# A change to a kernel

A Trainium2 kernel in raw Bass. Each change is traced through the code before it is run; then its result is given, and at the end why.

## The inputs

From the reference program:

~~~python
D_MODEL = 1024
BATCH = 1
SEQ = 256
DEPTH = 2
N_META = 16
NORM_EPS = 1e-6
RWKV_HEADS = 8
RWKV_HEAD_DIM = 64
RWKV_WIDTH = RWKV_HEADS * RWKV_HEAD_DIM
LORA_W = 64
LORA_A = 64
LORA_G = 128
RWKV_IN = 3 * RWKV_WIDTH + LORA_W + LORA_A + LORA_G
GN_EPS = 64e-5
LRU_BLOCKS = 8
LRU_BLOCK = 64
LRU_WIDTH = LRU_BLOCKS * LRU_BLOCK
CONV_WIDTH = 4
LRU_C = 8.0
EVEN_IN = RWKV_IN + 2 * LRU_WIDTH
EVEN_MIX = RWKV_WIDTH + LRU_WIDTH
GLA_HEADS = 4
GLA_DK = 128
GLA_DV = 256
GLA_KEY_WIDTH = GLA_HEADS * GLA_DK
GLA_VAL_WIDTH = GLA_HEADS * GLA_DV
GLA_LORA = 16
GLA_TAU = 16.0
GLA_CHUNK = 64
ODD_IN = 2 * GLA_KEY_WIDTH + 2 * GLA_VAL_WIDTH + GLA_LORA
N_GROUPS = 4
EXPERTS_PER_GROUP = 8
N_EXPERTS = N_GROUPS * EXPERTS_PER_GROUP
TOP_K = 2
EXPERT_FF = 256
N_EVEN = (DEPTH + 1) // 2
N_ODD = DEPTH // 2
kernel_name = 'hybrid_rwkv7_rglru_gla_hmoe'
~~~

The reference program's inputs, by name, type and shape:

~~~text
x: float32 [1, 256, 1024]
meta: float32 [16, 1024]
e_norm: float32 [1, 1024]
e_w_in: float32 [1, 1024, 2816]
e_mu: float32 [1, 1792]
e_decay0: float32 [1, 512]
e_decay_up: float32 [1, 64, 512]
e_iclr0: float32 [1, 512]
e_iclr_up: float32 [1, 64, 512]
e_gate_up: float32 [1, 128, 512]
e_k_k: float32 [1, 512]
e_k_a: float32 [1, 512]
e_r_k: float32 [1, 512]
e_ln_g: float32 [1, 512]
e_ln_b: float32 [1, 512]
e_conv_w: float32 [1, 4, 512]
e_conv_b: float32 [1, 512]
e_lru_wa: float32 [1, 8, 64, 64]
e_lru_ba: float32 [1, 512]
e_lru_wx: float32 [1, 8, 64, 64]
e_lru_bx: float32 [1, 512]
e_lru_lambda: float32 [1, 512]
e_w_out: float32 [1, 1024, 1024]
o_norm: float32 [1, 1024]
o_w_in: float32 [1, 1024, 3088]
o_g_up: float32 [1, 16, 512]
o_g_b: float32 [1, 512]
o_head_gain: float32 [1, 1024]
o_w_out: float32 [1, 1024, 1024]
m_norm: float32 [2, 1024]
m_w_group: float32 [2, 1024, 4]
m_b_group: float32 [2, 4]
m_w_router: float32 [2, 1024, 32]
m_b_router: float32 [2, 32]
m_w_gate: float32 [2, 32, 1024, 256]
m_w_up: float32 [2, 32, 1024, 256]
m_w_down: float32 [2, 32, 256, 1024]
final_norm: float32 [1024]
~~~

## The kernel

This version passes the check below. Parts that the changes do not touch are left out, as marked.

~~~python
from contextlib import ExitStack
import concourse.bass as bass
from concourse import mybir
ALU = mybir.AluOpType
ACT = mybir.ActivationFunctionType
AXX = mybir.AxisListType.X
F32 = mybir.dt.float32
BF16 = mybir.dt.bfloat16
I32 = mybir.dt.int32
U32 = mybir.dt.uint32
P = 128
D = 1024
KD = D // P
META = 16
SEQ = 256
T = META + SEQ
L = 64
NC = 5
TP = NC * L
PAD = TP - T
EPS = 1e-6
GN_EPS = 64e-5
E_IN = 2816
O_IN = 3088
NE = 32
NG = 4
FF = 256
NQ = NE // 4
NU = 3 * NQ
CAP = 32
OVSTEPS = 6
MAXOV = 17
SLAB = 4 * TP
TILES = [(META, P), (META + P, P), (0, META)]
PV = {}
_at = 0
for _name, _rows in (("mu", 14), ("decay0", 4), ("iclr0", 4), ("k_k", 4), ("k_a", 4), ("r_k", 4), ("ln_g", 4),
                     ("ln_b", 4), ("conv_w", 16), ("conv_b", 4), ("ba", 4), ("bx", 4), ("lam", 4), ("g_b", 4),
                     ("gain", 8)):
    PV[_name] = _at
    _at += _rows
NPV = _at
UNIT_SLOT = [0, 1, 2, 3] * 3 + [1, 2, 3, 0, 1, 2, 0, 3, 1, 0, 2, 3]
UNIT_PREV = [max([v for v in range(u) if UNIT_SLOT[v] == UNIT_SLOT[u]], default=None) for u in range(NU)]
UNIT_TURN = [sum(UNIT_SLOT[v] == UNIT_SLOT[u] for v in range(u)) for u in range(NU)]
UNITS_A_SLOT = NU // 4
OV_UNIT = 8
OV_NEXT = 15
O_GROUPS = [(2048, 16), (0, 256), (256, 256), (512, 256), (768, 256)] + [(1024 + 256 * i, 256) for i in range(4)] \
    + [(2064 + 256 * i, 256) for i in range(4)]
O_UNITS = [1, 2, 2, 2, 2, 3, 3, 3, 3, 2, 2, 2, 2]
E_TILES = [14, 15, 16, 17, 18, 19, 20, 21, 12, 13, 4, 5, 6, 7, 0, 1, 2, 3, 8, 9, 10, 11]
def program(nc, a, out, y_dram):
    ctx = ExitStack()
    with ctx:
        def sb(name, shape, dt=F32):
            return ctx.enter_context(nc.sbuf_tensor(name, shape, dt))
        def sem(name):
            return ctx.enter_context(nc.semaphore(name))
        ps = ctx.enter_context(nc.psum_tensor("ps", [P, 8, 512], F32))
        M = sb("M", [P, 45312])
        H = sb("H", [P, 3, D])
        W = M[:, 10240:10240 + 21 * SLAB]
        ident = sb("ident", [P, P])
        ones = sb("ones", [P, P])
        onesbd = sb("onesbd", [P, P])
        id64 = sb("id64", [P, 64])
        before = sb("before", [P, P])
# ... lines 69 to 73 left out
        gnT = sb("gnT", [P, 4, KD])
# ... lines 75 to 81 left out
        BI = sb("BI", [P, 2, NG + NE])
# ... lines 83 to 88 left out
        def arr(first, *dims):
            n = 1
            for d in dims:
                n *= d
            v = W[:, first * SLAB:first * SLAB + n]
            names = " ".join("abcdef"[:len(dims)])
            return v.rearrange(f"p ({names}) -> p {names}", **{"abcdef"[i]: d for i, d in enumerate(dims)}) \
                if len(dims) > 1 else v
        block = ctx.enter_context(nc.Block())
        S = {}
        def s(name):
            if name not in S:
                S[name] = sem(name)
            return S[name]
        xnE = arr(19, KD, T)
        rT, kT, vT, aT, LW, CUM, EX, KK, KM = (arr(i, 4, TP) for i in (0, 1, 2, 3, 17, 18, 6, 7, 8))
        AR = arr(9, 4, NC, 2, L)
        Kt, Bt, BV, GT = (arr(i, 4, TP) for i in (11, 12, 13, 14))
        mixT = arr(15, 8, T)
        MA = arr(19, NC, 4, 2, L)
        MB = arr(17, NC, 4, 2, L)
        CT = arr(1, NC, 4, L)
        X, XT, YY = (arr(i, NC, 4, L) for i in (3, 4, 5))
        Vtk, Ktk, Btk = (arr(i, NC, 4, L) for i in (6, 7, 8))
        RH = W[:, 2 * SLAB:2 * SLAB + 256].rearrange("p (j v) -> p j v", j=4)
        nSA = W[:, 2 * SLAB + 256:2 * SLAB + 512].rearrange("p (j v) -> p j v", j=4)
        oT = arr(11, 4, TP)
        ST = W[:, 12 * SLAB:12 * SLAB + 256].rearrange("p (j v) -> p j v", j=4)
        STn = W[:, 12 * SLAB + 256:12 * SLAB + 512].rearrange("p (j v) -> p j v", j=4)
        raw = W[:, 4 * SLAB:4 * SLAB + 4 * 273].rearrange("p (s t) -> p s t", s=4)
        WA, GD, DT = (W[:, 5 * SLAB + i * T:5 * SLAB + (i + 1) * T] for i in range(3))
# ... lines 120 to 124 left out
        gnr = W[0:32, 14 * SLAB + 1152:14 * SLAB + 1280]
# ... lines 126 to 135 left out
        EB = arr(18, 4, TP)
        PT = arr(14, 3, 4, L)
# ... lines 138 to 140 left out
        SG = [arr(i, 4, FF) for i in (17, 18, 19, 20, 8)]
# ... lines 142 to 145 left out
        PLACE = {1: (0, 0), 2: (0, 1), 3: (1, 0), 4: (1, 1), 0: (2, 0)}
        slots = [M[:, b:b + 8192].rearrange("p (e w) -> p e w", e=4) for b in (0, 8192, 16384, 37120)]
        gu_w = [x.rearrange("p e (k f) -> p e k f", k=KD) for x in slots]
        dn_w = [x.rearrange("p e (k d) -> p e k d", k=2) for x in slots]
        ov_gu_w = M[:, 0:4096].rearrange("p (x k f) -> p x k f", x=2, k=KD)
        ov_dn_w = M[:, 4096:6144].rearrange("p (k d) -> p k d", k=2)
        def at(first, *dims):
            n = 1
            for d in dims:
                n *= d
            v = M[:, first:first + n]
            names = " ".join("abcd"[:len(dims)])
            return v.rearrange(f"p ({names}) -> p {names}", **{"abcd"[i]: d for i, d in enumerate(dims)}) \
                if len(dims) > 1 else v
        xn = at(24576, 3, KD, P)
        R = at(27648, 3, P)
        RW = [at(28032 + 384 * i, 3, P) for i in range(2)]
# ... lines 163 to 166 left out
        sil, hid, hidT = at(33664 + 128, FF), at(33920 + 128, FF), at(34176 + 128, 2, P)
        RT = [at(34560 + T * i, T) for i in range(2)]
        free = [35104]
        def rt(*dims):
            n = 1
            for d in dims:
                n *= d
            v = at(free[0], *dims)
            free[0] += n
            assert free[0] <= 37120
            return v
        LG = rt(3, NG + NE)
# ... lines 179 to 183 left out
        AA, WT, RM = (rt(3, NE) for _ in range(3))
# ... lines 185 to 189 left out
        RBC = [slice(272, 400), slice(272, 400), slice(272, 288)]
        TOK = [slice(16, 16 + P), slice(16 + P, T), slice(0, META)]
        @block.sync
        def _(sp):
# ... lines 194 to 200 left out
            def load_w(g):
                if g >= 5:
                    sp.wait_ge(s("proj_done"), 2 * (g - 4))
                c0 = E_TILES[2 * g] * P
                sp.dma_start(wring[:, g % 5], w_in[:, :, c0:c0 + 2 * P]).then_inc(s(f"ld_w{g % 5}"), 16)
# ... lines 206 to 239 left out
            def experts(y):
                gate, up = (a[key][y].rearrange("e (p k) f -> p e (k f)", k=KD) for key in ("m_w_gate", "m_w_up"))
                down = a["m_w_down"][y].rearrange("e (p k) d -> p e (k d)", k=2)
                for u in range(NU):
                    q, kind = divmod(u, 3)
                    j = UNIT_SLOT[u]
                    if u == 0:
                        if y == 0:
                            sp.wait_ge(s("proj_done"), 22)
                        else:
                            sp.wait_ge(s("oproj"), sum(O_UNITS))
                    elif u == 1:
                        sp.wait_ge(s("mix_ready"), y + 1)
                    elif u == 3:
                        sp.wait_ge(s("res_done"), 5 if y == 0 else 9)
                    elif u == OV_NEXT:
                        sp.wait_ge(s("ov_fin"), y + 1)
                    elif u >= 4:
                        sp.wait_ge(s("unit_done"), NU * y + UNIT_PREV[u] + 1)
                    src = (gate, up, down)[kind]
                    for h in range(2):
                        sp.dma_start(slots[j][:, 2 * h:2 * h + 2, :], src[:, 4 * q + 2 * h:4 * q + 2 * h + 2, :]) \
                            .then_inc(s(f"ld_s{j}"), 16)
                    if u == 11:
                        sp.wait_ge(s("unit_done"), NU * y + OV_UNIT + 1)
                        sp.wait_ge(s("npass"), y + 1)
                        passes = sp.value_load(np_i[0:1, y:y + 1], min_val=1, max_val=MAXOV)
                        extra[y + 1] = passes - 1
                        with sp.If(passes > 1):
                            with sp.Fori(1, passes) as i1:
                                i = i1 + extra[y] if y else i1
                                sp.wait_ge(s("ov_cur"), i)
                                sp.wait_ge(s("ov_free"), i)
                                sp.sem_inc(s("ov_go"), 1)
                                e = sp.value_load(ecur[0:1, y:y + 1], min_val=0, max_val=NE - 1)
                                sp.dma_start(M[:, 0:2048], gate[:, bass.ds(e, 1), :].rearrange("p a w -> p (a w)")) \
                                    .then_inc(s("ld_ov"), 16)
                                sp.dma_start(M[:, 2048:4096], up[:, bass.ds(e, 1), :].rearrange("p a w -> p (a w)")) \
                                    .then_inc(s("ld_ov"), 16)
                                sp.dma_start(M[:, 4096:6144], down[:, bass.ds(e, 1), :].rearrange("p a w -> p (a w)")) \
                                    .then_inc(s("ld_ov"), 16)
            experts(0)
            w_o = a["o_w_in"][0].rearrange("(k p) c -> p k c", k=KD)
            for g, (c0, w) in enumerate(O_GROUPS):
                if g == 0:
                    sp.wait_ge(s("unit_done"), NU - 2)
                if g == 5:
                    sp.wait_ge(s("unit_done"), NU)
                    sp.dma_start(wout, a["o_w_out"][0].rearrange("(k p) d -> p k d", p=P)).then_inc(s("ld_wout"), 16)
                if g >= 5:
                    sp.wait_ge(s("oproj"), sum(O_UNITS[:g - 4]))
                sp.dma_start(wring[:, g % 5, :, 0:w], w_o[:, :, c0:c0 + w]).then_inc(s(f"ld_w{g % 5}"), 16)
            experts(1)
            sp.wait_ge(s("unit_done"), 2 * NU - 2)
            sp.dma_start(fnb, a["final_norm"].rearrange("(o d) -> o d", o=1).broadcast_to([P, D])).then_inc(s("ld_fn"), 16)
            for n in range(2):
# ... lines 296 to 299 left out
        def _(act):
            extra = {0: 0}
            n_link = [0]
            def link(ins):
                n_link[0] += 1
                ins.then_inc(s("act_chain"), 1)
                act.wait_ge(s("act_chain"), n_link[0])
            n_warm = [0]
            def warm_up(func):
                n_warm[0] += 1
                nc.scalar.activation(warm[:, n_warm[0] - 1:n_warm[0]], epsb[:, 0:1], func)
            for n, v in enumerate((a["e_norm"], a["o_norm"], a["m_norm"][0:1, :], a["m_norm"][1:2, :])):
                act.dma_start(gnr[KD * n:KD * n + KD, :], v.rearrange("o (k c) -> (o k) c", c=P)).then_inc(s("ld_gn"), 16)
            act.wait_ge(s("eps_set"), 1)
            warm_up(ACT.Sqrt)
            def root(i, n, tmp):
                cnt = TILES[n][1]
                link(nc.scalar.activation(tmp[0:cnt, n], H[0:cnt, n, :], ACT.Square, accum_out=ss[0:cnt, i, n:n + 1]))
                nc.scalar.activation(rs[:, i, n:n + 1], ss[:, i, n:n + 1], ACT.Sqrt, bias=epsb[:, 0:1], scale=1.0 / D) \
                    .then_inc(s("sqr"), 1)
            def entry(y):
                for n in (2, 0, 1) if y else (0, 1, 2):
                    if y == 0:
                        act.wait_ge(s(f"ld_x{n}"), 16)
                    else:
                        act.wait_ge(s("acc"), 35 + (3, 5, 1)[n])
                    root(2 * y, n, junk)
                for i, n in enumerate((2, 0, 1) if y else (0, 1, 2)):
                    act.wait_ge(s("rb_done"), 3 * y + i + 1)
                    nc.scalar.activation(rsB[:, TOK[n]], ps[:, 5 + n, RBC[n]], ACT.Copy).then_inc(s("rb_set"), 1)
# ... lines 330 to 348 left out
            def aux(u, *ins_of):
                act.wait_ge(s("aux_done"), u + 1)
                nc.scalar.activation(*ins_of[:3], **ins_of[3]).then_inc(s("aux_evac"), 1)
# ... lines 352 to 432 left out
            def experts(y):
# ... lines 434 to 453 left out
                def normed(n):
                    nc.scalar.activation(xn[:, n], H[:, n, :].rearrange("p (d k) -> p k d", k=KD), ACT.Copy,
                                         scale=rs[:, 1 + 2 * y, n:n + 1]).then_inc(s("xn_set"), 1)
# ... lines 457 to 466 left out
                for q in range(NQ):
# ... lines 468 to 472 left out
                    act.wait_ge(s("ht_done"), n + 1)
                    nc.scalar.activation(hidT, ps[:, 0, FF:2 * FF].rearrange("p (k t) -> p k t", k=2), ACT.Copy).then_inc(s("hte"), 1)
                    act.wait_ge(s("dn_done"), 2 * n + 1)
                    nc.scalar.activation(yst[q % 2][:, 0:512], ps[:, 4, :], ACT.Copy).then_inc(s("ya"), 1)
                    if q == 3:
# ... lines 478 to 556 left out
        def _(pool):
            n_link = [0]
            def link(ins):
                n_link[0] += 1
                ins.then_inc(s("pool_chain"), 1)
                pool.wait_ge(s("pool_chain"), n_link[0])
            def keep(dst, src, pattern, base, mult=1, op=ALU.is_ge):
                link(pool.affine_select(out=dst, in_=src, pattern=pattern, compare_op=op, fill=0.0, base=base,
                                        channel_multiplier=mult))
# ... lines 566 to 570 left out
            for h in range(2):
# ... lines 572 to 574 left out
                keep(m_ar[r, 0, :], ones[r, 0:64], [[1, L]], -1, mult=-1)
                keep(m_ar[r, 1, :], ones[r, 0:64], [[1, L]], 0, mult=-1)
            link(pool.memset(m_lev[:, :, :], 0.0))
            for h in range(2):
                r = slice(64 * h, 64 * h + 64)
                for lev in range(6):
                    m = 1 << lev
                    nb = L // (2 * m)
                    dst = m_lev[r, lev, :].rearrange("p (b x r) -> p b x r", x=2, r=m)[:, :, 1, :]
                    one = ones[r, 0:nb * m].rearrange("p (b r) -> p b r", r=m)
                    keep(dst, one, [[-2 * m, nb], [0, m]], 0)
                    keep(dst, dst, [[2 * m, nb], [0, m]], m - 1, mult=-1)
            pool.iota(iota[:, :], [[1, P]], base=0, channel_multiplier=0, allow_small_or_imprecise_dtypes=True)
            for i in range(8):
                last = pool.memset(rev[:, i:i + 1], float(8 - i))
            link(last)
            pool.sem_inc(s("consts"), 1)
        @block.tensor
        def _(pe):
            extra = {0: 0}
            pe.sem_inc(s("ov_free"), 1)
            pe.sem_inc(s("ov_gu"), 1)
            pe.sem_inc(s("ov_d"), 1)
            pe.wait_ge(s("consts"), 1)
            pe.wait_ge(s("ld_gn"), 64)
            pe.transpose(ps[:, 7, 288:320], gnr, ident[0:32, 0:32]).then_inc(s("gn_tr"), 1)
            def turned(n, ks):
                for k in ks:
                    if n < 2:
                        pe.transpose(ps[:, k, TOK[n]], H[:, n, k * P:(k + 1) * P], ident[:, :])
                    else:
                        pe.matmul(ps[:, k, TOK[n]], H[:, n, k * P:(k + 1) * P], ident[:, 0:META], start=True, stop=True)
            def spread(y, order):
                for i, n in enumerate(order):
                    pe.wait_ge(s("diag"), 3 * y + i + 1)
                    cnt = TILES[n][1]
                    pe.matmul(ps[:, 5 + n, RBC[n]], ones[:, :], diag[:, P * n:P * n + cnt], start=True, stop=True) \
                        .then_inc(s("rb_done"), 1)
            def normed(y, k):
                pe.wait_ge(s("xn"), KD * y + k + 1)
            for n in range(3):
                pe.wait_ge(s(f"ld_x{n}"), 16)
                if n == 0:
                    turned(n, range(7))
                    pe.wait_ge(s("gn_set"), 1)
                    turned(n, range(7, KD))
                else:
                    turned(n, range(KD))
            spread(0, (0, 1, 2))
            def proj(n):
                if n >= 4:
                    pe.wait_ge(s("proj_evac"), n - 3)
                if n % 2 == 0:
                    g = n // 2
                    pe.wait_ge(s(f"ld_w{g % 5}"), 16 * (g // 5 + 1))
                for k in range(KD):
                    if n == 0:
                        normed(0, k)
                    ins = pe.matmul(ps[:, n % 4, 0:T], wring[:, (n // 2) % 5, k, (n % 2) * P:(n % 2) * P + P],
                                    xnE[:, k], start=(k == 0), stop=(k == KD - 1))
                ins.then_inc(s("proj_done"), 1)
            def aux(u, *pairs, n=T):
                if u >= 4:
                    pe.wait_ge(s("aux_evac"), u - 3)
                for out_rows, lhs, rhs in pairs:
                    ins = pe.matmul(ps[out_rows, 4 + u % 4, 0:n], lhs, rhs, start=True, stop=True)
                ins.then_inc(s("aux_done"), 1)
            full = slice(0, P)
            proj(0)
            proj(1)
            pe.wait_ge(s("ld_pv"), 240)
            pe.transpose(ps[:, 6, 288:288 + NPV], pvr[0:NPV, :], ident[0:NPV, 0:NPV]).then_inc(s("pv_tr"), 1)
            for n in range(2, 10):
                proj(n)
# ... lines 649 to 677 left out
            for c in range(NC):
# ... lines 679 to 683 left out
                HALF = (slice(0, 64), slice(64, P))
# ... lines 685 to 701 left out
            def couple_x(n):
                c = n % NC
                pe.wait_ge(s("x_set"), n + 1)
                if n >= 2:
                    pe.wait_ge(s("y_evac"), n - 1)
                for j in range(4):
                    for h in range(2):
                        r = slice(64 * h, 64 * h + 64)
                        ins = pe.matmul(ps[r, 4 + n % 2, j * L:(j + 1) * L], CT[r, c, j], X[r, c, j],
                                        start=True, stop=True)
                ins.then_inc(s("y_done"), 1)
# ... lines 713 to 729 left out
            for c in range(NC):
                t = slice(c * L, (c + 1) * L)
                pe.wait_ge(s("st_set"), c + 1)
                def heads(bank, *terms, js=range(4)):
                    for j in js:
                        for i, (lhs, rhs) in enumerate(terms):
                            for h in range(2):
                                r = slice(64 * h, 64 * h + 64)
                                ins = pe.matmul(ps[r, bank, j * L:(j + 1) * L], lhs(r, j), rhs(r, j),
                                                start=(i == 0), stop=(i == len(terms) - 1))
                    return ins
# ... lines 741 to 756 left out
            pe.wait_ge(s("o_add"), NC)
            for j in range(4):
                aux(28 + j, (full, onesbd[:, :], oT[:, j, PAD:TP]))
            for j in range(4):
                pe.wait_ge(s("o_sq"), j + 1)
                aux(32 + j, (full, onesbd[:, :], X.rearrange("p c j t -> p (c j t)").rearrange(
                    "p (j t) -> p j t", j=4)[:, j, PAD:TP]))
            def out_proj(y):
                pe.wait_ge(s("ld_wout"), 16 * (y + 1))
                pe.wait_ge(s("mix_ready"), y + 1)
                if y == 0:
                    for k in range(8):
                        for g in range(4):
                            ins = pe.matmul(ps[32 * g:32 * g + META, 4, 0:256], mixT[:, k, TOK[2]],
                                            wout[:, k, 256 * g:256 * g + 256], start=(k == 0), stop=(k == 7))
                    ins.then_inc(s("res_done"), 1)
                def half(n, hf):
                    for k in range(8):
                        ins = pe.matmul(ps[:, 2 * n + hf, :], mixT[:, k, TOK[n]], wout[:, k, 512 * hf:512 * hf + 512],
                                        start=(k == 0), stop=(k == 7))
                    ins.then_inc(s("res_done"), 1)
                def turned(n, ks, bank):
                    for k in ks:
                        ins = pe.transpose(ps[:, bank, (k % 4) * P:(k % 4) * P + P], H[:, n, k * P:(k + 1) * P], ident[:, :])
                    ins.then_inc(s("hr_tr"), 1)
                def logits(n):
                    cnt = TILES[n][1]
                    for k in range(KD):
                        ins = pe.matmul(ps[0:cnt, 2 if n == 1 else 4, n * 36:n * 36 + 36], hrT[:, k, TOK[n]], wrc[:, k, :],
                                        start=(k == 0), stop=(k == KD - 1))
                    return ins
                h0 = 5 * y
                half(0, 0)
                half(0, 1)
                half(1, 0)
                pe.wait_ge(s("h_res"), h0 + 3 - y)
                turned(0, range(0, 4), 5)
                turned(0, range(4, 8), 6)
                if y == 0:
                    for k in range(KD):
                        ins = pe.matmul(ps[:, 1, k * META:(k + 1) * META], H[:, 2, k * P:(k + 1) * P], ident[:, 0:META],
                                        start=True, stop=True)
                    ins.then_inc(s("hr_tr"), 1)
                half(1, 1)
                pe.wait_ge(s("h_res"), h0 + 4 - y)
                turned(1, range(0, 4), 7)
                pe.wait_ge(s("wrc_set"), y + 1)
                pe.wait_ge(s("hr_act"), 1 + 3 * y)
                pe.wait_ge(s("hr_dve"), 1 + 2 * y)
                ins = logits(0)
                if y == 0:
                    pe.wait_ge(s("hr_act"), 2)
                    ins = logits(2)
                ins.then_inc(s("lg_done"), 1)
                pe.wait_ge(s("h_res"), h0 + 5 - y)
                turned(1, range(4, 8), 0)
                pe.wait_ge(s("hr_act"), (3, 5)[y])
                pe.wait_ge(s("hr_dve"), 2 + 2 * y)
                logits(1).then_inc(s("lg_done"), 1)
            def experts(y):
                nt = 3 - y
                units = ([] if y else [(2, 0)]) + [(0, 0), (0, 1), (1, 0), (1, 1)]
                nu = len(units)
                acc0 = 40 * y
                pe.wait_ge(s("A_set"), y + 1)
                terms = [[(before, 0)], [(ones, 0), (before, 1)]]
                if nt == 3:
                    terms.append([(ones, 0), (ones, 1), (before, 2)])
                for n, t in enumerate(terms):
                    for i, (lhs, x) in enumerate(t):
                        c = TILES[x][1]
                        pe.matmul(ps[:, 7, n * NE:(n + 1) * NE], lhs[0:c, :], AA[0:c, x], start=(i == 0), stop=(i == len(t) - 1))
                for x in range(nt):
                    c = TILES[x][1]
                    ins = pe.matmul(ps[:, 7, 96:96 + NE], ones[0:c, :], AA[0:c, x], start=(x == 0), stop=(x == nt - 1))
                ins.then_inc(s("rk_done"), 1)
                def gather():
                    for k in range(KD):
                        for n in range(nt):
                            ins = pe.matmul(ps[:, 1 + k // 4, (k % 4) * P:(k % 4) * P + P], xn[:, n, k, :], R[:, n, :],
                                            start=(n == 0), stop=(n == nt - 1))
                    return ins
                def turn_back(rw):
                    for n in range(nt):
                        ins = pe.matmul(ps[:, 6, TOK[n]], rw[:, n, :], ident[:, 0:TILES[n][1]], start=True, stop=True)
                    return ins
                def combine(j, rt_, ys):
                    n, hf = units[j]
                    bank = 6 + j % 2
                    if n < 2:
                        return pe.matmul(ps[:, bank, :], rt_[:, TOK[n]], ys[:, 512 * hf:512 * hf + 512], start=True, stop=True)
                    for g in range(4):
                        ins = pe.matmul(ps[32 * g:32 * g + META, bank, 0:256], rt_[:, TOK[n]], ys[:, 256 * g:256 * g + 256],
                                        start=True, stop=True)
                    return ins
                def combined(q):
                    n = NQ * y + q
                    pe.wait_ge(s("ya"), n + 1)
                    pe.wait_ge(s("yd"), n + 1)
                    pe.wait_ge(s("rt_set"), n + 1)
                    for j in range(nu):
                        if j >= 2:
                            pe.wait_ge(s("acc"), acc0 + nu * q + j - 1)
                        combine(j, RT[q % 2], yst[q % 2]).then_inc(s("cb"), 1)
                def loaded(u):
                    pe.wait_ge(s(f"ld_s{UNIT_SLOT[u]}"), 32 * (UNITS_A_SLOT * y + UNIT_TURN[u] + 1))
                def half_gu(u, q, x):
                    for k in range(KD):
                        for e in range(4):
                            ins = pe.matmul(ps[32 * e:32 * e + 32, 3 * x, 0:FF], xgT[q % 2][:, k, 32 * e:32 * e + 32],
                                            gu_w[UNIT_SLOT[u]][:, e, k, :], start=(k == 0), stop=(k == KD - 1))
                    ins.then_inc(s("gate_done" if x == 0 else "up_done"), 1)
                    pe.wait_ge(s("gate_done" if x == 0 else "up_done"), NQ * y + q + 1)
                    pe.sem_inc(s("unit_done"), 1)
                pe.wait_ge(s("xn_set"), (3, 5)[y])
                pe.wait_ge(s("R_set"), NQ * y + 1)
                gather().then_inc(s("g_done"), 1)
                for q in range(NQ):
                    n = NQ * y + q
                    pe.wait_ge(s("xg_set"), n + 1)
                    loaded(3 * q)
                    half_gu(3 * q, q, 0)
                    if q:
                        combined(q - 1)
                    loaded(3 * q + 1)
                    half_gu(3 * q + 1, q, 1)
                    pe.wait_ge(s("RW_set"), n + 1)
                    if n:
                        pe.wait_ge(s("acc"), acc0 + nu * q)
                    turn_back(RW[q % 2]).then_inc(s("rt_done"), 1)
                    if q < NQ - 1:
                        pe.wait_ge(s("R_set"), n + 2)
                        gather().then_inc(s("g_done"), 1)
                    pe.wait_ge(s("hid"), n + 1)
                    for k in range(2):
                        ins = pe.transpose(ps[:, 0, FF + k * P:FF + (k + 1) * P], hid[:, k::2], ident[:, :])
                    ins.then_inc(s("ht_done"), 1)
                    pe.wait_ge(s("hte"), n + 1)
                    u = 3 * q + 2
                    loaded(u)
                    for hf in range(2):
                        for k in range(2):
                            for e in range(4):
                                r = slice(32 * e, 32 * e + 32)
                                ins = pe.matmul(ps[r, 4 + hf, :], hidT[:, k, r], dn_w[UNIT_SLOT[u]][:, e, k, 512 * hf:512 * hf + 512],
                                                start=(k == 0), stop=(k == 1))
                        ins.then_inc(s("dn_done"), 1)
                    pe.wait_ge(s("dn_done"), 2 * n + 2)
                    pe.sem_inc(s("unit_done"), 1)
                    if q == 3:
                        pe.wait_ge(s("npass"), y + 1)
                        passes = pe.value_load(np_i[0:1, y:y + 1], min_val=1, max_val=MAXOV)
                        extra[y + 1] = passes - 1
                        with pe.If(passes > 1):
                            pe.wait_ge(s("xg_set"), n + 2)
                            pe.wait_ge(s("ya"), n + 1)
# ... lines 913 to 961 left out
            def decayed_rows():
                pe.wait_ge(s("kd_set"), 1)
                pe.wait_ge(s("gx_evac"), 4)
                for h in range(4):
                    for c in range(NC):
                        sl, half = PLACE[c]
                        ins = pe.matmul(ps[64 * half:64 * half + 64, 4 + sl, h * P:(h + 1) * P],
                                        KDc[:, h, c * L:(c + 1) * L], ident[:, :], start=True, stop=True)
                ins.then_inc(s("kdt_done"), 1)
# ... lines 971 to 1058 left out
        def _(v):
            extra = {0: 0}
            n_link = [0]
            def link(ins):
                n_link[0] += 1
                ins.then_inc(s("dve_chain"), 1)
                v.wait_ge(s("dve_chain"), n_link[0])
            def col(name, j):
                return pv[:, PV[name] + j:PV[name] + j + 1]
# ... lines 1068 to 1076 left out
            def invert(i, n):
                n_rec[0] += 1
                v.wait_ge(s("sqr"), n_rec[0])
                v.reciprocal(rs[:, i, n:n + 1], rs[:, i, n:n + 1]).then_inc(s("rec"), 1)
                v.wait_ge(s("rec"), n_rec[0])
            def entry(y, dst):
                for n in (2, 0, 1) if y else (0, 1, 2):
                    invert(2 * y, n)
                    cnt = TILES[n][1]
                    v.tensor_scalar(diag[:, 128 * n:128 * n + cnt], ident[:, 0:cnt], rs[:, 2 * y, n:n + 1], None, ALU.mult) \
                        .then_inc(s("diag"), 1)
                v.wait_ge(s("rb_set"), 3 * y + 3)
                for k in range(KD):
                    stt(out=dst[:, k], in0=ps[:, k, 0:T], scalar=gnT[:, y, k:k + 1], in1=rsB, op0=ALU.mult, op1=ALU.mult) \
                        .then_inc(s("xn"), 1)
            v.wait_ge(s("gn_tr"), 1)
            v.tensor_copy(gnT[:, :, :].rearrange("p n k -> p (n k)"),
                          ps[:, 7, 288:320]).then_inc(s("gn_set"), 1)
            v.wait_ge(s("consts"), 1)
            entry(0, xnE)
            v.memset(xb[:, :, 0:3], 0.0)
            v.memset(raw[:, :, 0:1], 0.0)
            for x in (rT, kT, vT, aT, EX):
                if x is not EX:
                    v.memset(x[:, :, 0:PAD], 0.0)
            v.memset(reset[:, :], 1.0)
            link(v.memset(EX[:, :, 0:PAD], 0.0))
# ... lines 1104 to 1136 left out
            def shift(i, dst, m):
                v.wait_ge(s("proj_evac"), 9 + i)
                q = raw[:, i % 4]
                link(tt(DT, q[:, 0:T], q[:, 1:T + 1], ALU.subtract))
                stt(out=dst, in0=DT, scalar=col("mu", m), in1=q[:, 1:T + 1], op0=ALU.mult, op1=ALU.add) \
                    .then_inc(s("shifted"), 1)
                v.wait_ge(s("shifted"), i + 1)
# ... lines 1144 to 1173 left out
            def ch(x):
                return x.rearrange("p j (c t) -> p (j c) t", t=L)
# ... lines 1176 to 1201 left out
            def over(m, n):
                return m[:, None, :].to_broadcast([P, n, m.shape[-1]]) if len(m.shape) == 2 else None
# ... lines 1204 to 1213 left out
            def wide(m):
                return m.unsqueeze(1).to_broadcast([P, 4 * NC, L])
# ... lines 1216 to 1218 left out
            def couple(lev, c):
                return tt(CT[:, c], MA[:, c, :, 0], m_lev[:, lev].unsqueeze(1).to_broadcast([P, 4, L]), ALU.mult)
# ... lines 1221 to 1236 left out
            for c in range(NC):
# ... lines 1238 to 1240 left out
                v.wait_ge(s("o_done"), c + 1)
                tt(ST, STn, dlast[:, :, c:c + 1].to_broadcast([P, 4, L]), ALU.mult).then_inc(s("st_set"), 1)
                v.wait_ge(s("o_evac"), c + 1)
                v.wait_ge(s("osa_done"), c + 1)
                oc = oT[:, :, c * L:(c + 1) * L]
                tt(oc, oc, ps[:, 4, 0:256].rearrange("p (j t) -> p j t", j=4), ALU.add).then_inc(s("o_add"), 1)
            oq = X.rearrange("p c j t -> p (c j t)").rearrange("p (j t) -> p j t", j=4)
            mean, root = LW, CUM
            for j in range(4):
                v.wait_ge(s("aux_evac"), 29 + j)
                v.wait_ge(s("o_add"), NC)
                link(tt(oT[:, j, PAD:TP], oT[:, j, PAD:TP], mean[:, j, 0:T], ALU.subtract))
                tt(oq[:, j, PAD:TP], oT[:, j, PAD:TP], oT[:, j, PAD:TP], ALU.mult).then_inc(s("o_sq"), 1)
            for j in range(4):
                v.wait_ge(s("aux_evac"), 33 + j)
                link(v.reciprocal(root[:, j, 0:T], root[:, j, 0:T]))
                link(tt(oT[:, j, PAD:TP], oT[:, j, PAD:TP], root[:, j, 0:T], ALU.mult))
                link(v.tensor_scalar(oT[:, j, PAD:TP], oT[:, j, PAD:TP], col("ln_g", j), col("ln_b", j), ALU.mult, ALU.add))
                link(tt(oT[:, j, PAD:TP], oT[:, j, PAD:TP], BV[:, j, PAD:TP], ALU.add))
                ins = tt(mixT[:, j], oT[:, j, PAD:TP], GT[:, j, PAD:TP], ALU.mult)
            ins.then_inc(s("mix_ready"), 1)
            def experts(y):
                nt = 3 - y
                h0 = 5 * y
                ri = 1 + 2 * y
                v.wait_ge(s("ld_wr"), 160)
                tt(wrc[:, :, :], wrr[:, y], gnT[:, 2 + y].unsqueeze(2).to_broadcast([P, KD, NG + NE]), ALU.mult).then_inc(s("wrc_set"), 1)
                link(v.memset(LG, 0.0))
                def res_add(m, n, hf):
                    v.wait_ge(s("res_done"), h0 + m)
                    c = slice(512 * hf, 512 * hf + 512)
                    tt(H[:, n, c], H[:, n, c], ps[:, 2 * n + hf, :], ALU.add).then_inc(s("h_res"), 1)
                if y == 0:
                    v.wait_ge(s("res_done"), 1)
                    for g in range(4):
                        c = slice(256 * g, 256 * g + 256)
                        ins = tt(H[0:META, 2, c], H[0:META, 2, c], ps[32 * g:32 * g + META, 4, 0:256], ALU.add)
                    ins.then_inc(s("h_res"), 1)
# ... lines 1279 to 1297 left out
                def wide3(x, n):
                    return x[:, t_].unsqueeze(2).to_broadcast([P, nt, n])
                def first_max(dst, src, top, n, tmp):
                    link(tt(tmp[:, t_], src, wide3(top, n), ALU.is_equal))
                    link(tt(tmp[:, t_], tmp[:, t_], rev[:, 8 - n:].unsqueeze(1).to_broadcast([P, nt, n]), ALU.mult))
                    link(v.tensor_reduce(gsum[:, t_], tmp[:, t_], AXX, ALU.max))
                    link(tt(dst[:, t_], tmp[:, t_], wide3(gsum, n), ALU.is_equal))
# ... lines 1305 to 1307 left out
                def groups(x):
                    return x[:, t_].unsqueeze(3).to_broadcast([P, nt, NG, 8])
                def inner(x):
                    return x[:, t_].unsqueeze(2).to_broadcast([P, nt, NG, 8])
# ... lines 1312 to 1338 left out
                def by_slot(x):
                    return x[:, t_].rearrange("p t (e c) -> p t e c", e=4)
                def onehot(q):
                    if NQ * y + q:
                        v.wait_ge(s("RW_set"), NQ * y + q)
                    tt(by_slot(R), iota[:, 0:CAP].unsqueeze(1).unsqueeze(1).to_broadcast([P, nt, 4, CAP]),
                       RM[:, t_, 4 * q:4 * q + 4].unsqueeze(3).to_broadcast([P, nt, 4, CAP]), ALU.is_equal).then_inc(s("R_set"), 1)
                    v.wait_ge(s("R_set"), NQ * y + q + 1)
                    tt(by_slot(RW[q % 2]), by_slot(R), WT[:, t_, 4 * q:4 * q + 4].unsqueeze(3).to_broadcast([P, nt, 4, CAP]),
                       ALU.mult).then_inc(s("RW_set"), 1)
                def gathered(q):
                    for b in range(2):
                        ins = tt(xgT[q % 2][:, 4 * b:4 * b + 4], ps[:, 1 + b, :].rearrange("p (k t) -> p k t", k=4),
                                 gm[:, y, 4 * b:4 * b + 4].unsqueeze(2).to_broadcast([P, 4, P]), ALU.mult)
                    return ins
# ... lines 1354 to 1356 left out
                def accumulate(j):
                    n, hf = units[j]
                    if n < 2:
                        c = slice(512 * hf, 512 * hf + 512)
                        return tt(H[:, n, c], H[:, n, c], ps[:, 6 + j % 2, :], ALU.add)
                    for g in range(4):
                        c = slice(256 * g, 256 * g + 256)
                        ins = tt(H[0:META, 2, c], H[0:META, 2, c], ps[32 * g:32 * g + META, 6 + j % 2, 0:256], ALU.add)
                    return ins
                def accumulated(q):
                    for j in range(nu):
                        v.wait_ge(s("cb"), acc0 + nu * q + j + 1)
                        accumulate(j).then_inc(s("acc"), 1)
                onehot(0)
                v.wait_ge(s("g_done"), NQ * y + 1)
                gathered(0).then_inc(s("xg_set"), 1)
                for q in range(NQ):
# ... lines 1374 to 1398 left out
                    if q < NQ - 1:
                        v.wait_ge(s("g_done"), n + 2)
                        gathered(q + 1).then_inc(s("xg_set"), 1)
                    v.wait_ge(s("dn_done"), 2 * n + 2)
                    v.tensor_copy(yst[q % 2][:, 512:1024], ps[:, 5, :]).then_inc(s("yd"), 1)
                    if q == 3:
# ... lines 1405 to 1411 left out
                                def step(ins):
                                    n_step[0] += 1
                                    ins.then_inc(s("ov_v"), 1)
                                    v.wait_ge(s("ov_v"), i * OVSTEPS + n_step[0])
# ... lines 1416 to 1466 left out
            def halves(x, m):
                return flat(x).rearrange("p (b x r) -> p b x r", x=2, r=m)
            def level_in(i):
                m = L >> (i + 1)
                nb = SLAB // (2 * m)
                e, c = halves((EB, EA)[i % 2], m), halves(CU, m)
                ref = c[:, :, 0, m - 1:m].to_broadcast([P, nb, m])
                tt(e[:, :, 0], ref, c[:, :, 0], ALU.subtract)
                tt(e[:, :, 1], c[:, :, 1], ref, ALU.subtract).then_inc(s("lev_in"), 1)
# ... lines 1476 to 1511 left out
            for x in range(8):
                ins = v.tensor_scalar(rr[:, x], rr[:, x], col("gain", x), None, ALU.mult)
            link(ins)
            for h in range(4):
                v.wait_ge(s("og_rs"), h + 1)
                link(v.reciprocal(LA[:, h, 0:T], LA[:, h, 0:T]))
                for x in range(2):
                    link(tt(rr[:, 2 * h + x], rr[:, 2 * h + x], LA[:, h, 0:T], ALU.mult))
                    ins = tt(mixT[:, 2 * h + x], oG[:, 2 * h + x, PAD:TP], rr[:, 2 * h + x], ALU.mult)
            ins.then_inc(s("mix_ready"), 1)
            experts(1)
            v.wait_ge(s("ld_fn"), 16)
            for n in range(2):
                invert(4, n)
                stt(out=H[:, n, :], in0=H[:, n, :], scalar=rs[:, 4, n:n + 1], in1=fnb, op0=ALU.mult, op1=ALU.mult) \
                    .then_inc(s("out_set"), 1)
_INS = ['x', 'meta', 'e_norm', 'e_w_in', 'e_mu', 'e_decay0', 'e_decay_up', 'e_iclr0', 'e_iclr_up', 'e_gate_up', 'e_k_k',
        'e_k_a', 'e_r_k', 'e_ln_g', 'e_ln_b', 'e_conv_w', 'e_conv_b', 'e_lru_wa', 'e_lru_ba', 'e_lru_wx', 'e_lru_bx',
        'e_lru_lambda', 'e_w_out', 'o_norm', 'o_w_in', 'o_g_up', 'o_g_b', 'o_head_gain', 'o_w_out', 'm_norm',
        'm_w_group', 'm_b_group', 'm_w_router', 'm_b_router', 'm_w_gate', 'm_w_up', 'm_w_down', 'final_norm']
def kernel(**inputs):
# ... lines 1533 to 1537 left out
    for name in _INS:
        x = _np.ascontiguousarray(inputs[name])
        arrays[f"in_{name}_dram"] = x
        args[name] = nc.dram_tensor(f"in_{name}_dram", x.shape, mybir.dt.from_np(x.dtype), kind="ExternalInput").ap()
    out = nc.dram_tensor("out_0_dram", (1, SEQ, D), F32, kind="ExternalOutput").ap()
    y_rows = nc.dram_tensor("y_rows", (2 * T, D), F32).ap()
# ... lines 1544 to 1547 left out
~~~

## The check

Each version is built for the chip and then run in the instruction-level simulator with its race detector on. The run must end, and the outputs must be finite and agree with the reference within bounds. A version can fail by a data race, a semaphore race, a deadlock, NaN or inf, wrong values, a read of memory that it has not written, or a refusal by the build. The simulator fills memory that was never written with NaN and refuses most reads of bytes that still belong to an earlier tile.

## Change 1, to the kernel above

~~~diff
--- before.py
+++ after.py
@@ -43,7 +43,7 @@
 UNIT_SLOT = [0, 1, 2, 3] * 3 + [1, 2, 3, 0, 1, 2, 0, 3, 1, 0, 2, 3]
 UNIT_PREV = [max([v for v in range(u) if UNIT_SLOT[v] == UNIT_SLOT[u]], default=None) for u in range(NU)]
 UNIT_TURN = [sum(UNIT_SLOT[v] == UNIT_SLOT[u] for v in range(u)) for u in range(NU)]
-UNITS_A_SLOT = NU // 4
+UNITS_A_SLOT = [UNIT_SLOT[:NU - 1].count(j) for j in range(4)]
 OV_UNIT = 8
 OV_NEXT = 15
 O_GROUPS = [(2048, 16), (0, 256), (256, 256), (512, 256), (768, 256)] + [(1024 + 256 * i, 256) for i in range(4)] \
@@ -249,7 +249,7 @@
                         else:
                             sp.wait_ge(s("oproj"), sum(O_UNITS))
                     elif u == 1:
-                        sp.wait_ge(s("mix_ready"), y + 1)
+                        sp.wait_ge(s("mix_part"), 4 * y + 4)
                     elif u == 3:
                         sp.wait_ge(s("res_done"), 5 if y == 0 else 9)
                     elif u == OV_NEXT:
@@ -258,8 +258,9 @@
                         sp.wait_ge(s("unit_done"), NU * y + UNIT_PREV[u] + 1)
                     src = (gate, up, down)[kind]
                     for h in range(2):
+                        landed = s(f"ld_last{h}") if u == NU - 1 else s(f"ld_s{j}")
                         sp.dma_start(slots[j][:, 2 * h:2 * h + 2, :], src[:, 4 * q + 2 * h:4 * q + 2 * h + 2, :]) \
-                            .then_inc(s(f"ld_s{j}"), 16)
+                            .then_inc(landed, 16)
                     if u == 11:
                         sp.wait_ge(s("unit_done"), NU * y + OV_UNIT + 1)
                         sp.wait_ge(s("npass"), y + 1)
@@ -596,8 +597,11 @@
             pe.sem_inc(s("ov_gu"), 1)
             pe.sem_inc(s("ov_d"), 1)
             pe.wait_ge(s("consts"), 1)
-            pe.wait_ge(s("ld_gn"), 64)
-            pe.transpose(ps[:, 7, 288:320], gnr, ident[0:32, 0:32]).then_inc(s("gn_tr"), 1)
+            def keep_busy(n, bank):
+                for _ in range(n):
+                    pe.matmul(ps[:, bank, :].rearrange("p (a c) -> p a c", a=4), ones[:, :],
+                              ones[:, :].unsqueeze(1).to_broadcast([P, 4, P]), start=True, stop=True)
+            keep_busy(2, 7)
             def turned(n, ks):
                 for k in ks:
                     if n < 2:
@@ -614,12 +618,9 @@
                 pe.wait_ge(s("xn"), KD * y + k + 1)
             for n in range(3):
                 pe.wait_ge(s(f"ld_x{n}"), 16)
-                if n == 0:
-                    turned(n, range(7))
-                    pe.wait_ge(s("gn_set"), 1)
-                    turned(n, range(7, KD))
-                else:
-                    turned(n, range(KD))
+                turned(n, range(KD))
+            pe.wait_ge(s("ld_gn"), 64)
+            pe.transpose(ps[:, 4, 288:320], gnr, ident[0:32, 0:32]).then_inc(s("gn_tr"), 1)
             spread(0, (0, 1, 2))
             def proj(n):
                 if n >= 4:
@@ -763,7 +764,9 @@
                     "p (j t) -> p j t", j=4)[:, j, PAD:TP]))
             def out_proj(y):
                 pe.wait_ge(s("ld_wout"), 16 * (y + 1))
-                pe.wait_ge(s("mix_ready"), y + 1)
+                pe.wait_ge(s("mix_part"), 4 * y + 2)
+                keep_busy(4, 5)
+                pe.wait_ge(s("mix_part"), 4 * y + 4)
                 if y == 0:
                     for k in range(8):
                         for g in range(4):
@@ -813,6 +816,7 @@
                 pe.wait_ge(s("hr_act"), (3, 5)[y])
                 pe.wait_ge(s("hr_dve"), 2 + 2 * y)
                 logits(1).then_inc(s("lg_done"), 1)
+                keep_busy(4, 6)
             def experts(y):
                 nt = 3 - y
                 units = ([] if y else [(2, 0)]) + [(0, 0), (0, 1), (1, 0), (1, 1)]
@@ -830,6 +834,7 @@
                     c = TILES[x][1]
                     ins = pe.matmul(ps[:, 7, 96:96 + NE], ones[0:c, :], AA[0:c, x], start=(x == 0), stop=(x == nt - 1))
                 ins.then_inc(s("rk_done"), 1)
+                keep_busy(2, 6)
                 def gather():
                     for k in range(KD):
                         for n in range(nt):
@@ -859,7 +864,7 @@
                             pe.wait_ge(s("acc"), acc0 + nu * q + j - 1)
                         combine(j, RT[q % 2], yst[q % 2]).then_inc(s("cb"), 1)
                 def loaded(u):
-                    pe.wait_ge(s(f"ld_s{UNIT_SLOT[u]}"), 32 * (UNITS_A_SLOT * y + UNIT_TURN[u] + 1))
+                    pe.wait_ge(s(f"ld_s{UNIT_SLOT[u]}"), 32 * (UNITS_A_SLOT[UNIT_SLOT[u]] * y + UNIT_TURN[u] + 1))
                 def half_gu(u, q, x):
                     for k in range(KD):
                         for e in range(4):
@@ -893,14 +898,19 @@
                     ins.then_inc(s("ht_done"), 1)
                     pe.wait_ge(s("hte"), n + 1)
                     u = 3 * q + 2
-                    loaded(u)
-                    for hf in range(2):
-                        for k in range(2):
-                            for e in range(4):
-                                r = slice(32 * e, 32 * e + 32)
-                                ins = pe.matmul(ps[r, 4 + hf, :], hidT[:, k, r], dn_w[UNIT_SLOT[u]][:, e, k, 512 * hf:512 * hf + 512],
-                                                start=(k == 0), stop=(k == 1))
-                        ins.then_inc(s("dn_done"), 1)
+                    if q < NQ - 1:
+                        loaded(u)
+                    for es in (range(0, 2), range(2, 4)) if q == NQ - 1 else (range(4),):
+                        if q == NQ - 1:
+                            pe.wait_ge(s(f"ld_last{es[0] // 2}"), 16 * (y + 1))
+                        for hf in range(2):
+                            for k in range(2):
+                                for e in es:
+                                    r = slice(32 * e, 32 * e + 32)
+                                    ins = pe.matmul(ps[r, 4 + hf, :], hidT[:, k, r],
+                                                    dn_w[UNIT_SLOT[u]][:, e, k, 512 * hf:512 * hf + 512], start=(k == 0), stop=(k == 1))
+                            if es[-1] == 3:
+                                ins.then_inc(s("dn_done"), 1)
                     pe.wait_ge(s("dn_done"), 2 * n + 2)
                     pe.sem_inc(s("unit_done"), 1)
                     if q == 3:
@@ -1085,13 +1095,14 @@
                     cnt = TILES[n][1]
                     v.tensor_scalar(diag[:, 128 * n:128 * n + cnt], ident[:, 0:cnt], rs[:, 2 * y, n:n + 1], None, ALU.mult) \
                         .then_inc(s("diag"), 1)
+                if y == 0:
+                    v.wait_ge(s("gn_tr"), 1)
+                    v.tensor_copy(gnT[:, :, :].rearrange("p n k -> p (n k)"), ps[:, 4, 288:320]).then_inc(s("gn_set"), 1)
+                    v.wait_ge(s("gn_set"), 1)
                 v.wait_ge(s("rb_set"), 3 * y + 3)
                 for k in range(KD):
                     stt(out=dst[:, k], in0=ps[:, k, 0:T], scalar=gnT[:, y, k:k + 1], in1=rsB, op0=ALU.mult, op1=ALU.mult) \
                         .then_inc(s("xn"), 1)
-            v.wait_ge(s("gn_tr"), 1)
-            v.tensor_copy(gnT[:, :, :].rearrange("p n k -> p (n k)"),
-                          ps[:, 7, 288:320]).then_inc(s("gn_set"), 1)
             v.wait_ge(s("consts"), 1)
             entry(0, xnE)
             v.memset(xb[:, :, 0:3], 0.0)
@@ -1257,8 +1268,7 @@
                 link(tt(oT[:, j, PAD:TP], oT[:, j, PAD:TP], root[:, j, 0:T], ALU.mult))
                 link(v.tensor_scalar(oT[:, j, PAD:TP], oT[:, j, PAD:TP], col("ln_g", j), col("ln_b", j), ALU.mult, ALU.add))
                 link(tt(oT[:, j, PAD:TP], oT[:, j, PAD:TP], BV[:, j, PAD:TP], ALU.add))
-                ins = tt(mixT[:, j], oT[:, j, PAD:TP], GT[:, j, PAD:TP], ALU.mult)
-            ins.then_inc(s("mix_ready"), 1)
+                tt(mixT[:, j], oT[:, j, PAD:TP], GT[:, j, PAD:TP], ALU.mult).then_inc(s("mix_part"), 1)
             def experts(y):
                 nt = 3 - y
                 h0 = 5 * y
@@ -1518,7 +1528,7 @@
                 for x in range(2):
                     link(tt(rr[:, 2 * h + x], rr[:, 2 * h + x], LA[:, h, 0:T], ALU.mult))
                     ins = tt(mixT[:, 2 * h + x], oG[:, 2 * h + x, PAD:TP], rr[:, 2 * h + x], ALU.mult)
-            ins.then_inc(s("mix_ready"), 1)
+                ins.then_inc(s("mix_part"), 1)
             experts(1)
             v.wait_ge(s("ld_fn"), 16)
             for n in range(2):
~~~

### Trace

1. The diff, in order:
- `UNITS_A_SLOT` becomes a list over slots, without unit 23.
- SP `experts`: the u == 1 wait moves from `mix_ready` to `mix_part` at 4y+4. Unit 23's two DMAs now increment `ld_last0` and `ld_last1`.
- PE start: `keep_busy(n, bank)` is defined and called on bank 7. The `gnr` transpose moves after all tile transposes and goes to bank 4, columns 288:320. The PE wait on `gn_set` is gone.
- PE `out_proj`: waits on `mix_part` 4y+2, runs `keep_busy(4, 5)`, then waits on 4y+4. It ends with `keep_busy(4, 6)`.
- PE `experts`: `keep_busy(2, 6)` after the ranks, `loaded` indexed by slot, and the last quad's down product split in two.
- DVE: the `gnT` copy moves into `entry(0)` and reads bank 4. `mix_part` is incremented four times per layer.

2. Slot counts. `UNIT_SLOT[:23]` holds slot 0 at 0, 4, 8, 15, 18, 21 (six). Slot 1 is at 1, 5, 9, 12, 16, 20 and slot 2 at 2, 6, 10, 13, 17, 22 (six each). Slot 3 is at 3, 7, 11, 14, 19 (five). Slot 3, layer 1, u = 19: turn 4, so the wait is 32·(5+4+1) = 320. SP has added 5·32 in layer 0 and 5·32 in layer 1, which is 320. Slot 0, layer 1, u = 0: 32·(6+0+1) = 224, against 192 + 32. The first and last trips agree.

3. Unit 23. PE guards `loaded(u)` with `if q < NQ - 1`, so u = 23 never waits on `ld_s3`. For q = 7, `es` is range(0,2) and then range(2,4), with waits on `ld_last0` and `ld_last1` at 16(y+1). The DMA for h writes `slots[3][:, 2h:2h+2]`, the same two experts. Each semaphore gets one 16 per layer. Could the layer 1 increment meet the layer 0 wait? SP issues it only after `unit_done` 24+20, which PE reaches long after that wait. The Trainium skill says that only the full 16 means all data of a DMA has landed, and each wait here is for the full count of one DMA.

4. Split accumulation. For each `es`, hf and k run in order with `start=(k == 0)`. Every expert writes its own rows 32e..32e+31, so the zero region of one start is that bank and quadrant alone. The second pass clears quadrants 2 and 3 and leaves 0 and 1. `dn_done` rises only if `es[-1] == 3`: once per hf, two per quad, so 2n+1 and 2n+2 still hold. At 2n+1 ACT reads bank 4; is PE still writing there? The first pass put both banks' rows 0 to 63 down earlier, and what remains is bank 5, hf = 1. The Trainium skill states that matmuls complete in program order, so the increment covers the first pass too.

5. Kernel start. `keep_busy(2, 7)` follows `pe.wait_ge(s("consts"), 1)`, so it comes after Pool's first constants, `ones` among them. Output [128, 4, 128] is 512 fp32, one bank; the moving operand repeats `ones` with a zero step on a free dimension, and partitions stay in dim 0. The same queue then writes bank 7 by `turned`, and nothing has read that bank yet.

6. `gnr`. Tile transposes use bank 4 columns 0:272, so 288:320 is free, and nothing accumulates there. PE goes on to `spread`, in banks 5, 6 and 7. DVE reads bank 4 after `gn_tr`. Could PE write bank 4 during that read? `proj(0)` waits for `xn` >= 1, which DVE gives after the copy. Could this lock? PE's `gn_tr` needs only `ld_gn` and the `ld_x` loads; DVE's `diag` precedes its wait for `gn_tr`; `spread` needs `diag`. There is no cycle.

7. `gnT` is written, `gn_set` is waited on by DVE itself, and only then does `stt` read `gnT[:, y, k:k + 1]`. That closes the same-engine read after write. `gnr` stays live longer, at slab 14 offset 1152. The later DVE memsets of `raw` and the pads follow `entry(0)`, hence `gn_tr`; `wring` fits in M below 10240 (five buffers of 2048). The place of `junk` is left out, but ACT's writes of it were not ordered after the transpose before either.

8. `mix_part`, layer 0: one increment per j, so 4; layer 1: the line stands inside `for h`, giving 8. The last increment is the same instruction that used to raise `mix_ready`, so 4y+4 covers what it covered. All printed increments come from DVE in order. No printed wait on `mix_ready` remains. Whether a left-out line has one cannot be read.

9. `keep_busy(4, 5)`, y = 0. Bank 5 last held `aux(33)` (4 + 33 % 4 = 5), which ACT evacuates. Does `mix_part` >= 2 cover that read? DVE at j = 1 ran `v.wait_ge(s("aux_evac"), 33 + j)`, or 34, reached by the evacuation of u = 33. Units 34 and 35, in banks 6 and 7, may still be read, and those banks are untouched. Bank 4 is written only after 4y+4, as before.

10. The same call, y = 1. The wait is 6, so DVE has passed `og_rs` >= 2. The banks ACT reads for `og_rs` 3 and 4 are in left-out lines, so this stays undecided; no printed line places them in bank 5.

11. `keep_busy(4, 6)`. Bank 6 received `turned(0, range(4, 8), 6)`. `logits(0)` waited for `hr_act` 1+3y and `hr_dve` 1+2y, since it needs every k of tile 0 in `hrT`, including those from bank 6; the evacuating lines themselves are left out. PE then passed still higher counts. The logits lie in banks 2 and 4. `keep_busy(2, 6)` runs beside DVE's read of bank 7, a different bank. `turn_back` later overwrites bank 6 from the same queue with `start=True`.

12. Weighing. Counts, halves and bank choices agree wherever printed. The riskiest new access is the write of bank 5 while the mix is half made; in layer 0 it is closed by `v.wait_ge(s("aux_evac"), 33 + j)`, while in layer 1 it rests on lines left out. No fault follows from the printed code, so the forecast is that the version will pass, with some risk of a data race in bank 5.

Verdict before the run: it passes the check (chance of passing: 80 in 100).

### Result

The version passed the check. It also gave the right result on a Trainium2 chip.

## Why change 1 passed

A near version failed with a semaphore race:

~~~text
SemaphoreRace: PE (I-3855) waits for semaphore $121 ld_s3 >= 176, which can be met by SP (I-217) (incremented it to 176) and also by SP (I-218) (incremented it to 192): on hardware the wait may pass after either.
~~~

From that version to this one:

~~~diff
--- before.py
+++ after.py
@@ -44,5 +44,5 @@
 UNIT_PREV = [max([v for v in range(u) if UNIT_SLOT[v] == UNIT_SLOT[u]], default=None) for u in range(NU)]
 UNIT_TURN = [sum(UNIT_SLOT[v] == UNIT_SLOT[u] for v in range(u)) for u in range(NU)]
-UNITS_A_SLOT = NU // 4
+UNITS_A_SLOT = [UNIT_SLOT[:NU - 1].count(j) for j in range(4)]
 OV_UNIT = 8
 OV_NEXT = 15
@@ -259,6 +259,7 @@
                     src = (gate, up, down)[kind]
                     for h in range(2):
+                        landed = s(f"ld_last{h}") if u == NU - 1 else s(f"ld_s{j}")
                         sp.dma_start(slots[j][:, 2 * h:2 * h + 2, :], src[:, 4 * q + 2 * h:4 * q + 2 * h + 2, :]) \
-                            .then_inc(s(f"ld_s{j}"), 16)
+                            .then_inc(landed, 16)
                     if u == 11:
                         sp.wait_ge(s("unit_done"), NU * y + OV_UNIT + 1)
@@ -863,6 +864,6 @@
                             pe.wait_ge(s("acc"), acc0 + nu * q + j - 1)
                         combine(j, RT[q % 2], yst[q % 2]).then_inc(s("cb"), 1)
-                def loaded(u, part=32):
-                    pe.wait_ge(s(f"ld_s{UNIT_SLOT[u]}"), 32 * (UNITS_A_SLOT * y + UNIT_TURN[u]) + part)
+                def loaded(u):
+                    pe.wait_ge(s(f"ld_s{UNIT_SLOT[u]}"), 32 * (UNITS_A_SLOT[UNIT_SLOT[u]] * y + UNIT_TURN[u] + 1))
                 def half_gu(u, q, x):
                     for k in range(KD):
@@ -898,6 +899,9 @@
                     pe.wait_ge(s("hte"), n + 1)
                     u = 3 * q + 2
+                    if q < NQ - 1:
+                        loaded(u)
                     for es in (range(0, 2), range(2, 4)) if q == NQ - 1 else (range(4),):
-                        loaded(u, 16 if es[-1] == 1 else 32)
+                        if q == NQ - 1:
+                            pe.wait_ge(s(f"ld_last{es[0] // 2}"), 16 * (y + 1))
                         for hf in range(2):
                             for k in range(2):
~~~

The change could most easily have broken at unit 23, whose down product starts when half of its weights have landed. The near version waited for that half on the slot's own semaphore: 32·(6·0 + 5) + 16 = 176. SP sends both halves as two DMAs in flight, and each added 16 to `ld_s3`. The message names both, taking the count to 176 and to 192. The writes of these two DMAs are not ordered, so 176 did not say that experts 0 and 1 had landed.

In this version `landed = s(f"ld_last{h}") if u == NU - 1 else s(f"ld_s{j}")` gives each half its own semaphore. PE waits for `16 * (y + 1)`, which only that half can complete. Layer 1's unit 23 DMAs follow `unit_done` >= 24 + 20 = 44, past layer 0's waits. `UNITS_A_SLOT` drops unit 23, so slot 3 counts five units a layer and the other slots six. The parent waited for both halves, 192, which only both can supply.

The rule comes from the message, and the Trainium skill's DMA page agrees: two DMAs in flight that share a semaphore can fill each other's count, so a wait that counts only one of them needs a semaphore of its own.

The trace in hindsight. The forecast was right. Step 3 decided it: one semaphore per half, one 16 per layer, next increment behind `unit_done` 44. Step 2's 320 and 224, step 4's two `dn_done` per quad and step 9's 34 recount correctly.

Step 6 is false in one word: "needs only `ld_gn` and the `ld_x` loads". PE has also passed `pe.wait_ge(s("consts"), 1)`. Every printed Pool wait is on its own `pool_chain`, so no printed cycle arises.

Steps 7, 8, 10 and 11 rested partly on left-out lines: the places of `wring` and `junk`, any remaining `mix_ready` wait, the banks of `og_rs`, the readers of bank 6. The pass with the race detector on settles step 10's doubt about bank 5 and step 8's about a leftover wait for this run.

To carry over. When a wait on two DMAs in flight is split so that work starts after the first, check that each DMA has its own semaphore, and that the per-slot totals no longer count the increments moved away.
